# A change to a kernel

A Trainium2 kernel in raw Bass. Each change is traced through the code before it is run; then its result is given, and at the end why.

## The inputs

From the reference program:

~~~python
D_MODEL = 1024
BATCH = 1
SEQ = 256
DEPTH = 2
HEAD_DIM = 64
SCALE = HEAD_DIM ** -0.5
ROPE_THETA = 10000.0
NORM_EPS = 1e-5
BAND = 128
A_HEADS = 8
A_KV_HEADS = 2
A_GROUP = A_HEADS // A_KV_HEADS
CMP_BLOCK = 32
CMP_STRIDE = 16
CMP_HIDDEN = 256
SEL_BLOCK = 64
SEL_TOPK = 16
NSA_WINDOW = 512
NSA_QBLOCK = 64
N_BRANCH = 3
B_HEADS = 8
B_KV_HEADS = 2
B_GROUP = B_HEADS // B_KV_HEADS
B_WINDOW = 128
C_HEADS = 16
C_PATTERNS = ((128, 1), (512, 4), (2048, 16))
A_Q = A_HEADS * HEAD_DIM
A_KV = A_KV_HEADS * HEAD_DIM
A_GATES = A_HEADS * N_BRANCH
B_Q = B_HEADS * HEAD_DIM
B_KV = B_KV_HEADS * HEAD_DIM
EVEN_IN = A_Q + 6 * A_KV + A_GATES + B_Q + 2 * B_KV
EVEN_MIX = A_Q + B_Q
ODD_IN = 3 * C_HEADS * HEAD_DIM
ODD_MIX = C_HEADS * HEAD_DIM
FFN_HIDDEN = -(-8 * D_MODEL // (3 * 256)) * 256
N_EVEN = (DEPTH + 1) // 2
N_ODD = DEPTH // 2
D_HEAD = 64
GRID_W = 64
Q_BLOCK = 128
RMS_EPS = 1e-6
H_A = D_MODEL // (2 * D_HEAD)
WIN_R = 8
WIN_C = 16
H_B = D_MODEL // (2 * D_HEAD)
def setup_inputs(seed=0):
    out = dict(first_inputs(seed))
    for name, value in second_inputs(seed + 1).items():
        if name != "x":
            out[name + "_2"] = value
    return out
def setup_inputs(seed=0):
    import zlib
    import numpy as np
    out = dict(_drawn_inputs(seed))
    spreads = {}
    factors = {'attn_norm': 4.511,
     'final_norm': 2.747,
     'cmp_pe_k': 8.0,
     'cmp_pe_v': 7.512,
     'sinks': 6.771,
     'gq_a_2': 6.423,
     'gk_a_2': 6.609,
     'rpb_a_2': 3.394,
     'gq_b_2': 8.0,
     'gk_b_2': 8.0,
     'g_cq_2': 8.0,
     'g_ckv_2': 5.942,
     'gq_c_2': 8.0,
     'gk_c_2': 8.0,
     'gq_d_2': 13.576,
     'lam_q1_2': 36.768,
     'lam_k1_2': 64.0,
     'lam_q2_2': 2.699,
     'lam_k2_2': 37.957,
     'gk_d_2': 4.001,
     'g_sub_d_2': 8.0}
    for name, (base, spread) in spreads.items():
        noise = np.random.default_rng([zlib.crc32(name.encode()), seed]).standard_normal(out[name].shape)
        drawn = base * np.exp(spread * noise) if base else spread * noise
        out[name] = __import__('jax').numpy.asarray(drawn.astype(out[name].dtype))
    for name, factor in factors.items():
        out[name] = (out[name] * factor).astype(out[name].dtype)
    return out
~~~

## The kernel

This version passes the check below. Parts that the changes do not touch are left out, as marked.

~~~python
import numpy as np
import concourse.bass as bass
from concourse import mybir
from contextlib import ExitStack
F32 = mybir.dt.float32
F32R = mybir.dt.float32r
BF16 = mybir.dt.bfloat16
ALU = mybir.AluOpType
ACT = mybir.ActivationFunctionType
AX = mybir.AxisListType
P = 128
T = 256
NT = T // P
D = 1024
KT = D // P
HD = 64
# ... lines 17 to 21 left out
MLA_D = 96
# ... lines 23 to 45 left out
    def projection(name, which=None):
# ... lines 47 to 91 left out
BANK = {d: 2 * (d % 2) for d in range(_d)}
# ... lines 93 to 129 left out
DVE_0 = [("KS",), ("D", 3), ("lo", 2, 1), ("lo", 2, 2), ("BT", 1), ("lo", 2, 3), ("D", 4), ("BT", 0), ("X", 0, 0),
# ... lines 131 to 135 left out
         ("SC", 5, 0), ("X", 6, 0), ("X", 6, 1), ("RQ", 0), ("SC", 5, 1), ("RK",), ("SC", 6, 0), ("X", 7, 0),
         ("X", 7, 1), ("ML", 0), ("D", 8), ("SC", 6, 1), ("ML", 1), ("SC", 7, 0), ("X", 8, 0), ("X", 8, 1),
         ("RQ", 1), ("SC", 7, 1), ("X", 9, 0), ("SC", 8, 0), ("X", 9, 1), ("SC", 8, 1), ("lo", 5, 1), ("X", 10, 0),
         ("X", 10, 1), ("SC", 9, 0), ("ML", 2), ("SC", 9, 1), ("ML", 3), ("X", 11, 0), ("X", 11, 1), ("SC", 10, 0),
         ("ML", 4), ("SC", 10, 1), ("SC", 11, 0), ("SC", 11, 1), ("ML", 5), ("lo", 5, 2), ("ML", 6), ("lo", 5, 3),
# ... lines 141 to 171 left out
DVE_1 = [("lo", 2, 0), ("lo", 2, 1), ("take", 0), ("lo", 2, 2), ("ROT", 0), ("take", 1), ("ROT", 1), ("lo", 2, 3),
         ("lo", 3, 0), ("lo", 3, 1), ("X", 0, 0), ("lo", 3, 2), ("X", 0, 1), ("take", 2), ("D", 5), ("D", 1),
         ("lo", 3, 3), ("X", 1, 0), ("SC", 0, 0), ("lo", 4, 0), ("lo", 4, 1), ("SC", 0, 1), ("X", 1, 1),
         ("lo", 4, 2), ("SC", 1, 0), ("SC", 1, 1), ("lo", 4, 3), ("take", 3), ("X", 2, 0), ("X", 2, 1), ("ROT", 3),
         ("X", 3, 0), ("X", 3, 1), ("SC", 2, 0), ("lo", 5, 0), ("SC", 2, 1), ("SC", 3, 0), ("lo", 5, 1),
         ("SC", 3, 1), ("take", 4), ("ROT", 4), ("ML", 0), ("lo", 5, 2), ("lo", 5, 3), ("X", 4, 0), ("X", 4, 1),
         ("D", 3), ("ML", 1), ("ML", 2), ("SC", 4, 0), ("X", 5, 0), ("D", 7), ("X", 5, 1), ("SC", 4, 1),
         ("lo", 6, 0), ("X", 6, 0), ("X", 6, 1), ("SC", 5, 0), ("SC", 5, 1), ("SC", 6, 0), ("take", 5), ("X", 7, 0),
         ("SC", 6, 1), ("X", 7, 1), ("ML", 3), ("lo", 6, 1), ("SC", 7, 0), ("SC", 7, 1), ("lo", 6, 2), ("ML", 4),
# ... lines 181 to 206 left out
DVE_2 = [("RD",), ("GT",), ("lo", 2, 0), ("take", 0), ("lo", 2, 1), ("RED", "qa"), ("lo", 2, 2), ("lo", 2, 3), ("take", 1),
         ("SCL", "qa"), ("lo", 3, 0), ("lo", 3, 1), ("lo", 3, 2), ("RED", "ka"), ("take", 2), ("SCL", "ka"),
         ("lo", 3, 3), ("lo", 4, 0), ("lo", 4, 1), ("lo", 5, 0), ("X", 0, 0), ("X", 0, 1), ("lo", 5, 1), ("take", 3),
         ("D", 1), ("X", 1, 0), ("X", 1, 1), ("RED", "qb"), ("SC", 0, 0), ("D", 3), ("SC", 0, 1), ("take", 4),
         ("lo", 5, 2), ("X", 2, 0), ("RED", "kb"), ("lo", 5, 3), ("SC", 1, 0), ("SC", 1, 1), ("SCL", "kb"),
         ("ROT", "kb", 0), ("X", 2, 1), ("SCL", "qb"), ("lo", 6, 0), ("lo", 6, 1), ("gt", 5), ("ROT", "qb", 0),
         ("ROT", "qb", 1), ("X", 3, 0), ("SC", 2, 0), ("X", 3, 1), ("SC", 2, 1), ("lo", 6, 2), ("X", 4, 0),
         ("lo", 6, 3), ("SC", 3, 0), ("X", 4, 1), ("SC", 3, 1), ("GM", 0), ("gt", 6), ("lo", 7, 0), ("SC", 4, 0),
         ("X", 5, 0), ("X", 5, 1), ("D", 5), ("SC", 4, 1), ("MP", 0), ("lo", 7, 1), ("SC", 5, 0), ("MP", 1),
         ("X", 6, 0), ("ML", 0), ("ML", 1), ("X", 6, 1), ("SC", 5, 1), ("lo", 7, 2), ("SC", 6, 0), ("MP", 2),
         ("MP", 3), ("X", 7, 0), ("X", 7, 1), ("ML", 2), ("SC", 6, 1), ("ML", 3), ("GM", 1), ("MP", 4), ("MP", 5), ("SC", 7, 0),
         ("SC", 7, 1), ("ML", 4), ("ML", 5), ("lo", 7, 3), ("MP", 6), ("MP", 7), ("ML", 6), ("ML", 7), ("lo", 8, 0),
# ... lines 219 to 237 left out
ACT_3 = [("take", 0), ("hi", 2, 0), ("LAMX",), ("hi", 2, 1), ("hi", 2, 2), ("hi", 2, 3), ("hi", 3, 0), ("hi", 3, 1),
         ("take", 1), ("SQ", "qd"), ("hi", 4, 0), ("LH", 0), ("hi", 5, 0), ("hi", 5, 1), ("hi", 5, 2), ("take", 2),
         ("SQ", "kd"), ("LH", 1), ("hi", 5, 3), ("take", 3), ("take", 4), ("SQ", "qc"), ("D", 0), ("hi", 6, 0),
         ("SQ", "kc"), ("hi", 6, 1), ("D", 2), ("E", 0, 0), ("E", 0, 1), ("hi", 6, 2), ("take", 5), ("C", 0, 1),
         ("hi", 6, 3), ("hi", 7, 0), ("E", 1, 0), ("E", 1, 1), ("E", 2, 0), ("hi", 7, 1), ("D", 6), ("OD", 0),
         ("E", 2, 1), ("D", 4), ("gt", 6, 0), ("hi", 7, 2), ("C", 1, 1), ("E", 3, 0), ("D", 8), ("E", 3, 1),
         ("hi", 7, 3), ("D", 10), ("hi", 8, 0), ("E", 4, 0), ("C", 2, 1), ("hi", 8, 1), ("E", 4, 1), ("hi", 8, 2),
         ("OD", 1), ("hi", 8, 3), ("OD", 2), ("C", 3, 1), ("E", 5, 0), ("E", 5, 1), ("C", 4, 0), ("hi", 9, 0),
         ("hi", 9, 1), ("C", 4, 1), ("OD", 3), ("E", 6, 0), ("gt", 7, 0), ("E", 6, 1), ("SILU",), ("C", 5, 0),
         ("C", 5, 1), ("E", 7, 0), ("E", 7, 1), ("C", 6, 0), ("C", 6, 1), ("OH", 0), ("C", 7, 0), ("MH", 4),
         ("OH", 1), ("C", 7, 1), ("MH", 5), ("MH", 6), ("hi", 9, 2), ("MH", 7), ("hi", 9, 3)]
DVE_3 = [("GT",), ("take", 0), ("LAMD",), ("lo", 2, 0), ("LS",), ("lo", 2, 1), ("lo", 2, 2), ("LSC",), ("lo", 2, 3),
         ("take", 1), ("LAMS",), ("lo", 3, 0), ("lo", 3, 1), ("RED", "qd"), ("LL", 0), ("lo", 4, 0), ("lo", 5, 0),
         ("SCL", "qd"), ("lo", 5, 1), ("take", 2), ("ROT", "qd"), ("RED", "kd"), ("lo", 5, 2), ("LL", 1),
# ... lines 252 to 259 stand in the diff
         ("X", 7, 1), ("ODG",), ("MP", 4), ("ON", 0), ("SC", 7, 0), ("ON", 1), ("SC", 7, 1), ("OL", 0), ("MP", 5), ("ML", 4),
         ("OL", 1), ("lo", 8, 1), ("lo", 8, 2), ("MP", 6), ("ML", 5), ("lo", 8, 3), ("lo", 9, 0), ("ML", 6),
         ("MP", 7), ("ML", 7), ("lo", 9, 1), ("lo", 9, 2), ("lo", 9, 3)]
POOL_3 = [("POW", "lora"), ("POW", "qd"), ("POW", "kd"), ("POW", "kc"), ("POW", "qc"), ("ODP",)]
number("norm6", range(4))
for _kind, *_at in PE_3:
    if _kind == "F":
        number("lora", _at)
# ... lines 268 to 277 left out
for _name, _n in [("ident", 128), ("gain0", KT), ("gain4", KT), ("gain5", KT), ("masks", 1152), ("cmask", 32), ("rope", 256), ("rope_q", 256), ("rope_ax", 256),
                  ("rope_mla", 128), ("rope_part", 64), ("fold", 64)]:
# ... lines 280 to 283 left out
for _name, _n in [("gq_a_2", 64), ("gk_a_2", 64), ("gq_b_2", 64), ("gk_b_2", 64), ("g_cq_2", 256), ("g_ckv_2", 128),
                  ("gq_c_2", 96), ("gk_c_2", 96), ("gq_d_2", 64), ("gk_d_2", 64), ("sinks", 8), ("lam_q1_2", 64),
# ... lines 286 to 289 left out
def net(nc, a, out):
    ctx = ExitStack()
    sems = {}
    def sem(name):
        if name not in sems:
            sems[name] = ctx.enter_context(nc.semaphore(name))
        return sems[name]
    BASE = 16896
    cursor = [BASE]
    def place(name, shape, dtype=F32, at=None):
        size = 2 if dtype == BF16 else 4
        for n in shape[1:]:
            size *= n
        where = cursor[0] if at is None else at
        t = nc.alloc_sbuf_tensor_at(name, shape, dtype, offset=where)
# ... lines 305 to 317 left out
    gtab = place("gtab", [P, NT, 4, HD])
# ... lines 319 to 323 left out
    small = place("small", [P, 736])
# ... lines 325 to 329 left out
    tmp = place("tmp", [P, 1536])
# ... lines 331 to 353 left out
    rope, rope_q, rope_ax = rt("rope", HD), rt("rope_q", HD), rt("rope_ax", HD)
    rope_mla, rope_part = rt("rope_mla", 32), rt("rope_part", 16)
    cmask = tab("cmask").rearrange("p (t c) -> p t c", t=NT)
    masks = tab("masks").rearrange("p (m c) -> p m c", m=3)
    gain = lambda n: gains[:, GAIN[n][0]:GAIN[n][0] + GAIN[n][1]]
    sinks = gain("sinks")
    zw = lambda w: z[:, 0:NT * w].rearrange("p (t n) -> p t n", t=NT)
    z0, z1, z2, z3 = zw(2072), zw(3072), zw(2304), zw(1952)
    gT = z[:, 4608:6656].rearrange("p (k t) -> p k t", k=KT)
    heads = lambda ap, w=HD: ap.rearrange("p t (h d) -> p t h d", d=w)
    kd = extra[:, 0:2560].rearrange("p (t h c d) -> p t h c d", t=NT, h=10, c=2)
# ... lines 365 to 372 left out
    lo_kv = extra[:, 1536:3584].rearrange("p (t n) -> p t n", t=NT)
    kcat = hA[:, :, 0:768].rearrange("p t (h d) -> p t h d", d=MLA_D)
    h1v = hA[:, 0, 512:1024].rearrange("p (f u h c) -> p f u h c", f=2, u=2, h=4)
    h1 = tmp[:, 1024:1280]
    sig = tmp[:, 1280:1408]
# ... lines 378 to 384 left out
    tm = lambda h, w=HD: tmp[:, 0:NT * h * w].rearrange("p (t h d) -> p t h d", t=NT, h=h)
# ... lines 386 to 388 left out
    tmp_kb = tmp[:, 1024:1280].rearrange("p (t h d) -> p t h d", t=NT, h=2)
    tmp_heads = lambda ap: tm(ap.shape[2], ap.shape[3])
    bc = lambda ap, shape: ap.to_broadcast(shape)
    ss, ms, rstd = small[:, 0:4], small[:, 4:6], small[:, 6:8]
    halfs = small[:, 8:72]
    hss, hrs = small[:, 72:136], small[:, 136:200]
    lora_ss, lora_rs = small[:, 248:252], small[:, 252:256]
    gates = small[:, 200:248].rearrange("p (t h b) -> p t h b", t=NT, h=8)
    esink = small[:, 280:296].rearrange("p (h t) -> p h t", t=NT)
    lam = small[:, 296:300]
    cm, cden, cfac = small[:, 300:316], small[:, 316:332], small[:, 332:348]
# ... lines 400 to 405 stand in the diff
    h1k = small[:, 604:664].rearrange("p (f n) -> p f n", f=2)
    kcT = small[:, 664:694]
    H1, KC, VC = OB + 1, 0, 64
    NORM_ORDER = {0: 0, 1: 1, 2: 2, 3: 3, 5: 4, 6: 5}
    NORM_EVENTS = {"ss": 4, "ms": 2, "rstd": 2, "h": 4}
    def norm_sem(what, k):
        return sem(f"norm4_{what}" if k == 4 else f"norm_{what}")
# ... lines 413 to 428 left out
    def unit_parts(n):
        name, c, k0, ks, w = UNITS[n]
        s = w_raw[:, n % RING, 0:ks * w].rearrange("p (k n) -> p k n", k=ks)
        rows = slice(k0 * P, (k0 + ks) * P)
        if name[:2] == "gu":
            src = a["w_gate_up"][int(name[2])][rows].rearrange("(k p) n -> p k n", p=P)
# ... lines 435 to 438 left out
        src = a[name][0][rows].rearrange("(k p) n -> p k n", p=P)
# ... lines 440 to 449 left out
    PREP = {
# ... lines 451 to 456 left out
        "prep3": [("qd", i) for i in range(4)] + [("kd", i) for i in range(4)]
        + [("qc", i) for i in range(8)] + [("kc", i) for i in range(8)],
    }
    BLOCK = {s: {key: n for n, key in enumerate(blocks)} for s, blocks in PREP.items()}
    def source(kind, i, t):
# ... lines 462 to 466 left out
        w, buf, lo = {"qp": (P, z0, 0), "qr": (P, hA, 0), "bq": (P, z0, 1304), "q": (P, z1, 0), "k": (P, z1, 1024),
                      "qa": (P, z2, 0), "ka": (P, z2, 512), "qb": (P, z2, 1536), "qd": (P, z3, 416),
                      "kd": (P, z3, 928), "qc": (MLA_D, lo_q, 0), "kc": (MLA_D, hA, 0)}[kind]
        return buf[:, t, lo + i * w:lo + (i + 1) * w]
    def pair_row(stage, kind, h):
        lo = HD * (h % 2)
        return reg[lo:lo + HD, BLOCK[stage][kind, h // 2], :]
    def dup_row(stage, kind, h, like):
        lo = HD * (like % 2)
        return reg[lo:lo + HD, BLOCK[stage][kind, h], :]
# ... lines 477 to 483 left out
    def instances(stage):
        out = []
        if stage == "attn0":
            for q, br, odd in ((q, br, odd) for q, br in BRANCHES_0 for odd in range(2)):
                    h = 2 * q + odd
                    kk, vlo = (("ks", 896), ("kw", 1152))[br]
                    out.append(dict(q=pair_row("prep0", "qr", h), k=dup_row("prep0", kk, h // 4, h),
                                    bias=mask_rows(0), v=(z0, vlo + HD * (h // 4), HD), causal=True, half=h % 2,
                                    pair=h // 2, first=br == 0, last=False, gate=(h, br + 1)))
            for h in range(8):
                out.append(dict(q=pair_row("prep0", "bq", h), k=dup_row("prep0", "bk", h // 4, h),
                                bias=mask_rows(1), v=(z0, 1944 + HD * (h // 4), HD), causal=True, half=h % 2,
                                pair=4 + h // 2, first=True, last=True, sink=h))
        if stage == "attn1":
            for h in range(16):
                out.append(dict(q=pair_row("prep1", "q", h), k=pair_row("prep1", "k", h), bias=mask_rows(2),
                                v=(z1, 2048 + HD * h, HD), causal=True, half=h % 2, pair=h // 2, first=True,
                                last=True))
        if stage == "attn2":
            for h in range(8):
                out.append(dict(q=pair_row("prep2", "qa", h), k=pair_row("prep2", "ka", h), bias=bias_rows(h),
                                v=(z2, 1024 + HD * h, HD), causal=False, half=h % 2, pair=h // 2, first=True,
                                last=True))
            for h in range(8):
                out.append(dict(q=pair_row("prep2", "qb", h), k=dup_row("prep2", "kb", h // 4, h), bias=None,
                                v=(z2, 2176 + HD * (h // 4), HD), causal=False, half=h % 2, pair=4 + h // 2,
                                first=True, last=True))
        if stage == "attn3":
            for h in range(8):
                out.append(dict(q=pair_row("prep3", "qd", h), k=pair_row("prep3", "kd", h), bias=None,
                                v=(z3, 1440 + P * (h // 2), P), causal=False, half=0, pair=h // 2,
                                first=True, last=True, lam=h % 2 == 1, diff=True))
            for h in range(8):
                out.append(dict(q=reg[0:MLA_D, BLOCK["prep3"]["qc", h], :], k=reg[0:MLA_D, BLOCK["prep3"]["kc", h], :],
                                bias=None, v=(lo_kv, P * h + HD, HD), causal=False, half=h % 2, pair=4 + h // 2,
# ... lines 519 to 559 left out
               6: ("w_in_o_2", 4), 7: ("w_in_o_2", 5), 8: ("w_out_o_2", 0), 9: ("w_out_o_2", 1)}
    DENSE_3 = {0: (DENSE["w_in_o_2"],), 1: (DENSE["w_in_o_2"] + 1,), 2: (DENSE["w_in_o_2"] + 2,),
               3: (DENSE["w_cq_b_2"], DENSE["w_cq_b_2"] + 1), 4: (DENSE["w_ckv_b_2"], DENSE["w_ckv_b_2"] + 1),
               5: (DENSE["w_in_o_2b"],)}
    def unit_3(c, k):
        return FIRST[CHUNK_3[c]] + k
    def dest_3(c):
        if c in (3, 4):
# ... lines 568 to 574 stand in the diff
        flat = reg[:, b:b + n // T, :].rearrange("p b t -> p (b t)")
        return flat.rearrange("p (t h d) -> p t h d", t=NT, d=w)
    def heads_of(name):
        return {"qd": heads(z3[:, :, 416:928]), "kd": heads(z3[:, :, 928:1440]), "qc": heads(lo_q, MLA_D), "kc": kcat}[name]
    def turned(stage, j):
        return j | 1 if INST[stage][j].get("diff") else j
    def product_of(stage, p):
# ... lines 582 to 584 left out
        lo = 1024 if stage == "attn2" else 0
        return tmp[:, lo + (p % 2) * T:lo + (p % 2) * T + T]
# ... lines 587 to 600 left out
    def _(sp):
# ... lines 602 to 613 left out
        for c in range(2):
            for t in range(NT):
                sp.wait_ge(acc_free[t], DENSE["w_out_o_2"] + c + 1)
                cols = slice(c * 512, c * 512 + 512)
                sp.dma_start(out[0, t * P:(t + 1) * P, cols], x[:, t, cols]).then_inc(sem("stored"), 16)
        sp.wait_ge(sem("stored"), 64)
    @block.gpsimd
    def _(pool):
        g = nc.gpsimd
        chain = [0]
        def link(ins):
            chain[0] += 1
            ins.then_inc(sem("pool_chain"), 1)
            pool.wait_ge(sem("pool_chain"), chain[0])
# ... lines 628 to 647 left out
        for t in range(NT):
            pool.wait_ge(acc_free[t], DENSE["w_in_e"] + 2)
            src = z0[:, t, 512:768].rearrange("p (h d) -> p h d", d=HD)
            for c in range(2):
                ins = g.tensor_copy(kd[:, t, 0:4, c, :], src)
# ... lines 653 to 659 left out
        for part, heads_ in enumerate((range(EARLY), range(EARLY, 8))):
            for half in range(2):
                for u in range(6):
                    dr = u - 2 - half
                    src = bass.AP(rp.tensor, rp.offset + 15 * 31 * heads_[0] + (dr + 7) * 31 + 15 - 63,
                                  [[1, 64], [15 * 31, len(heads_)], [1, 64]])
                    pool.dma_start(bias_parts[part][64 * half:64 * half + 64, :, u, :], src)\
                        .then_inc(sem("bias_in"), 16)
                    n_bias += 16
        def window(h):
            for half in range(2):
                part = bias_parts[h >= EARLY][64 * half:64 * half + 64, h - EARLY * (h >= EARLY)]
# ... lines 672 to 677 left out
            pool.sem_inc(sem("bias_ready"), 1)
# ... lines 679 to 689 left out
        for what, at in POOL_2:
# ... lines 691 to 704 left out
    def _(act):
# ... lines 706 to 717 left out
        def load_gain(k, wait, dst=None):
# ... lines 719 to 722 left out
            act.dma_start(gb[:, :] if dst is None else dst, src.partition_broadcast(P))\
               .then_inc(sem(f"gain{k}_in"), 16)
        def square(k, t, c, ready, count):
            act.wait_ge(ready, count)
            cols = slice(c * 512, c * 512 + 512)
            n.activation(hA[:, t, cols], x[:, t, cols], ACT.Square, scale=D ** -0.5,
                         accum_out=ss[:, 2 * t + c:2 * t + c + 1]).then_inc(norm_sem("ss", k), 1)
# ... lines 730 to 746 left out
        def drain(stage, fills):
            for k in fills:
                f = FILL[stage, k]
                if f % 2 == 0:
                    act.wait_ge(t_filled, f + 1)
                    rows = MLA_D if stage == "prep3" and k >= 4 else P
                    n.activation(reg[0:rows, 2 * k:2 * k + 2, :].rearrange("p b t -> p (b t)"),
                                 ps[0:rows, TB, :], ACT.Copy).then_inc(t_drained[0], 1)
        def take(name, c, dst, dense=None, done=None):
# ... lines 756 to 762 left out
            n.activation(dst[0][:, 0, lo:lo + w], ps[:, BANK[d], 0:w], ACT.Copy, scale=factor).then_inc(acc_free[0], 1)
# ... lines 764 to 792 left out
        def mix_high(stage, e):
# ... lines 794 to 797 left out
            elif stage == "attn3" and p - PAIR0[stage] < 4:
# ... lines 799 to 801 left out
                n.activation(od_sq_pair[:, k, :], ps[:, OB + p % 2, 0:T], ACT.Square).then_inc(mix_hi, 1)
# ... lines 803 to 811 left out
        def square_0(t):
            act.wait_ge(sem(f"x{t}_in"), 16)
            for c in range(2):
                cols = slice(c * 512, c * 512 + 512)
                n.activation(prob[:, 2 + c, :], x[:, t, cols], ACT.Square, scale=D ** -0.5,
                             accum_out=ss[:, 2 * t + c:2 * t + c + 1]).then_inc(norm_sem("ss", 0), 1)
# ... lines 818 to 833 left out
        def exponents(stage, j):
# ... lines 835 to 840 left out
            n.activation(prob[:, i % 4, 0:w], src[:, 0:w], ACT.Exp, bias=negm[:, i, 0:1], scale=sign,
                         accum_out=den[:, i, 0:1])
            n.activation(prob[:, i % 4, 256:512], src[:, 256:512], ACT.Exp, bias=negm[:, i, 1:2], scale=sign,
                         accum_out=den[:, i, 1:2]).then_inc(exp_ready, 1)
# ... lines 845 to 862 left out
        def compressed_values():
# ... lines 864 to 867 left out
            n.activation(kcT, ps[:, b, KC:KC + 2 * CMP], ACT.Copy, scale=SCALE).then_inc(sem("kc_sb"), 1)
# ... lines 869 to 872 left out
        def heads_0():
            for what, *at in ACT_0:
# ... lines 875 to 880 left out
                elif what == "GEXP":
                    for t in range(NT):
                        act.wait_ge(acc_free[t], DENSE["w_in_e"] + 3)
                    n.activation(small[:, 200:248].rearrange("p (t n) -> p t n", t=2), z0[:, :, 1280:1304], ACT.Exp,
                                 scale=-1.0).then_inc(sem("gate_exp"), 1)
# ... lines 886 to 892 left out
                elif what == "HX":
                    act.wait_ge(t_filled, FILL["HT", 0] + 1)
                    n.activation(sig, ps[:, TB + FILL["HT", 0] % 2, 0:128], ACT.Exp, scale=-1.0).then_inc(sem("h1_exp"), 1)
# ... lines 896 to 946 left out
        def square_final(t, c):
            act.wait_ge(acc_free[t], DENSE["down1"] + c + 1)
            n.activation(prob[:, 2 * t + c, :], x[:, t, c * 512:c * 512 + 512], ACT.Square, scale=D ** -0.5,
                         accum_out=ss[:, 2 * t + c:2 * t + c + 1]).then_inc(norm_sem("ss", 4), 1)
        def square_gained(t, c):
            act.wait_ge(sem("x_gained"), 2 * t + c + 1)
            n.activation(probT[:, 2 * t + c, :], hA[:, t, c * 512:c * 512 + 512], ACT.Square, scale=D ** -0.5,
                         accum_out=ss_final[:, 2 * t + c:2 * t + c + 1]).then_inc(norm_sem("ss", 5), 1)
        def tokens_final(t):
# ... lines 956 to 958 left out
            for c in range(2):
                cols = slice(c * 512, c * 512 + 512)
                n.activation(x[:, t, cols], hA[:, t, cols], ACT.Copy, scale=rstd_final[:, t:t + 1])\
# ... lines 962 to 978 left out
        def squares(name, src, count):
            act.wait_ge(sem(name + "_in"), 1)
            n.activation(tmp_heads(src), src, ACT.Square).then_inc(sem(name + "_sq"), 1)
# ... lines 982 to 984 left out
        def squares_2(name):
# ... lines 986 to 992 left out
            n.activation(dst, src, ACT.Square).then_inc(sem(name + "_sq"), 1)
# ... lines 994 to 1003 left out
        def heads_2():
            for what, *at in ACT_2:
# ... lines 1006 to 1019 left out
                elif what == "RR":
                    act.wait_ge(sem("factor_sum"), 1)
                    n.activation(rstd_row, ps[:, OB + 1, 0:T], ACT.Copy, scale=0.5).then_inc(sem("factor_row"), 1)
# ... lines 1023 to 1036 left out
            for d, buf, lo, w in dest_3(c):
                n.activation(buf[:, 0, lo:lo + w], ps[:, BANK[d], 0:w], ACT.Copy).then_inc(acc_free[0], 1)
        def squares_3(name):
            if name == "kc":
                act.wait_ge(sem("kcat"), 1)
                act.wait_ge(sem("qd_ms"), 1)
                act.wait_ge(sem("kd_ms"), 1)
            else:
# ... lines 1045 to 1051 stand in the diff
            act.wait_ge(t_filled, f + 1)
            n.activation(reg[0:rows, 2 * k:2 * k + 2, :].rearrange("p b t -> p (b t)"), ps[0:rows, TB + f % 2, :],
                         ACT.Copy).then_inc(t_drained[f % 2], 1)
        def heads_3():
            for what, *at in ACT_3:
                if what == "hi":
                    split(unit_3(*at) + 1)
                elif what == "take":
# ... lines 1060 to 1067 left out
                                 ps[:, TB + f % 2, :], ACT.Copy).then_inc(sem("lora_hi"), 1)
                elif what == "SQ":
                    squares_3(at[0])
                elif what == "D":
                    drain_3(at[0])
                elif what == "E":
                    exponents("attn3", 2 * at[0] + at[1])
                elif what == "C":
# ... lines 1076 to 1082 stand in the diff
                    c = at[0] - 6
                    act.wait_ge(units_used, LAST[CHUNK_3[at[0]]])
                    n.activation(gT[:, 4 * c:4 * c + 2, :].rearrange("p b t -> p (b t)"),
                                 ps[:, BANK[DENSE["gate_o"]], :], ACT.Copy).then_inc(acc_free[0], 1)
                elif what == "SILU":
                    for t in range(NT):
                        act.wait_ge(acc_free[t], DENSE["gate_o"] + 2)
# ... lines 1090 to 1101 left out
    def _(dve):
# ... lines 1103 to 1105 left out
        def link(ins):
            chain[0] += 1
            ins.then_inc(sem("dve_chain"), 1)
            dve.wait_ge(sem("dve_chain"), chain[0])
        def signal(ins, name, k=1):
# ... lines 1111 to 1121 left out
        def stats(k, t, eps, pieces):
            dve.wait_ge(norm_sem("ss", k), norm_at("ss", k) + pieces)
            v.scalar_tensor_tensor(out=ms[:, t:t + 1], in0=ss[:, 2 * t:2 * t + 1], scalar=eps,
                                   in1=ss[:, 2 * t + 1:2 * t + 2], op0=ALU.add, op1=ALU.add)\
             .then_inc(norm_sem("ms", k), 1)
        def scale(k, t, q, dst=None, g=None):
            dve.wait_ge(norm_sem("rstd", k), norm_at("rstd", k) + t + 1)
            if t == 0 and q == 0:
                dve.wait_ge(sem(f"gain{k}_in"), 16)
            cols = slice(q * 512, q * 512 + 512)
            v.scalar_tensor_tensor(out=(hA if dst is None else dst)[:, t, cols], in0=x[:, t, cols],
                                   scalar=rstd[:, t:t + 1], in1=(gb if g is None else g)[:, cols],
# ... lines 1134 to 1139 left out
        def gained(k, fill, column):
# ... lines 1141 to 1145 left out
            v.tensor_tensor(raw_block(k, fill), ps[:, TB + f % 2, :].rearrange("p (b t) -> p b t", b=4),
                            bc(column[:, kt:kt + 4].unsqueeze(2), [P, 4, P]), ALU.mult).then_inc(t_drained[f % 2], 1)
# ... lines 1148 to 1151 left out
        def norm_first(k, eps, pieces):
            stats(k, 0, eps, pieces)
            scale(k, 0, 0)
            scale(k, 0, 1)
        def norm_second(k, eps):
            stats(k, 1, eps, 4)
            for q in range(2):
                scale(k, 1, q)
# ... lines 1160 to 1162 left out
        def drain(stage, fills):
            for k in fills:
                f = FILL[stage, k]
                if f % 2:
                    dve.wait_ge(t_filled, f + 1)
                    rows = MLA_D if stage == "prep3" and k >= 4 else P
                    v.tensor_copy(reg[0:rows, 2 * k:2 * k + 2, :].rearrange("p b t -> p (b t)"),
                                  ps[0:rows, TB + 1, :]).then_inc(t_drained[1], 1)
# ... lines 1171 to 1187 left out
        def add(name, t, c):
# ... lines 1189 to 1191 left out
            cols = slice(c * 512, c * 512 + 512)
            v.tensor_tensor(x[:, t, cols], x[:, t, cols], ps[:, BANK[d] + t, :], ALU.add)\
# ... lines 1194 to 1246 left out
        def masked(stage, j):
# ... lines 1248 to 1253 left out
            for t in range(NT):
                w = P * (t + 1) if it["causal"] else T
                cols = slice(256 * t, 256 * t + w)
# ... lines 1257 to 1292 left out
        def rope_1(c):
# ... lines 1294 to 1297 left out
            dve.sem_inc(sem("qk1_ready"), 1)
# ... lines 1299 to 1338 left out
        dve.sem_inc(sem("q0_ready"), 1)
# ... lines 1340 to 1379 left out
        def keys_0(chunks, at, row, ready):
            wait_taken("w_in_e", chunks)
            rotate(heads(z0[:, :, at:at + P]), [kd[:, :, row:row + 2, 0, :], kd[:, :, row:row + 2, 1, :]], rope, 2, 32)
            dve.sem_inc(sem(ready), 1)
        def queries_0(k):
# ... lines 1385 to 1387 left out
            dve.sem_inc(sem("bq_ready"), 1)
        def maximum_0(p, h):
# ... lines 1390 to 1394 left out
            elif h:
# ... lines 1396 to 1398 left out
                dve.sem_inc(max_ready, 2)
                v.tensor_tensor(esink[:, k:k + 2, :], negm[:, i:i + 2, :],
                                bc(sinks[:, k:k + 2].unsqueeze(2), [P, 2, 2]), ALU.add).then_inc(sem("sink_shift"), 1)
# ... lines 1402 to 1434 left out
        def compressed_scores():
            cs = cexp.rearrange("p (u t h o c) -> p u t h o c", u=2, t=2, h=2, o=2)
            for odd in range(2):
# ... lines 1438 to 1440 left out
                for u in range(2):
                    ins = v.tensor_tensor(cs[:, u, :, :, odd, :], sc[:, u, :, :, 0:CMP],
                                          bc(cmask[:, :, 0:CMP].unsqueeze(2), [P, 2, 2, CMP]), ALU.add)
# ... lines 1444 to 1446 left out
            link(v.tensor_reduce(out=cm, in_=ce, axis=AX.X, op=ALU.max))
            link(v.tensor_scalar(cm, cm, NEG / 2, None, ALU.max))
            signal(v.tensor_tensor(ce, ce, bc(cm.unsqueeze(2), [P, 16, CMP]), ALU.subtract), "cmp_shift")
        def compressed_probs():
            dve.wait_ge(sem("cmp_exp"), 1)
            link(v.tensor_reduce(out=cden, in_=ce, axis=AX.X, op=ALU.add))
# ... lines 1453 to 1459 left out
            signal(v.tensor_tensor(pcmp.rearrange("p u t h c -> p (u t h) c")[:, :, 0:CMP], ce,
                                   bc(cfac.unsqueeze(2), [P, 16, CMP]), ALU.mult), "pcmp")
        def heads_0():
            for what, *at in DVE_0:
# ... lines 1464 to 1475 left out
                elif what == "SC":
# ... lines 1477 to 1494 left out
        def projection_out(name, index, k, eps):
            split(LAST[name, 1] + AHEAD)
            dve.wait_ge(units_used, LAST[name, 0])
            for t in range(NT):
                add(name, t, 0)
            dve.wait_ge(sem("out_first"), index)
            add(name, 0, 1)
# ... lines 1502 to 1507 left out
            add(name, 1, 1)
# ... lines 1509 to 1524 left out
        def tokens_gained(t):
            if t == 0:
                dve.wait_ge(sem("gain4_in"), 16)
            for c in range(2):
                cols = slice(c * 512, c * 512 + 512)
                v.tensor_tensor(hA[:, t, cols], x[:, t, cols], gb[:, cols], ALU.mult).then_inc(sem("x_gained"), 1)
        def stats_both(t):
            dve.wait_ge(norm_sem("ss", 4), 2 * t + 2)
            link(v.scalar_tensor_tensor(out=ms_final[:, t:t + 1], in0=ss[:, 2 * t:2 * t + 1], scalar=EPS_1,
                                        in1=ss[:, 2 * t + 1:2 * t + 2], op0=ALU.add, op1=ALU.add))
            dve.sem_inc(norm_sem("ms", 4), 1)
            dve.wait_ge(norm_sem("ss", 5), norm_at("ss", 5) + 2 * t + 2)
            link(v.scalar_tensor_tensor(out=ms_both[:, t:t + 1], in0=ms_final[:, t:t + 1], scalar=EPS_2,
                                        in1=ss_final[:, 2 * t:2 * t + 1], op0=ALU.mult, op1=ALU.add))
            v.tensor_tensor(ms[:, t:t + 1], ms_both[:, t:t + 1], ss_final[:, 2 * t + 1:2 * t + 2], ALU.add)\
# ... lines 1540 to 1548 left out
        tokens_gained(1)
        gained(5, 2, gain5)
        gained(5, 3, gain5)
        low_raw(5, 2)
        low_raw(5, 3)
        stats_both(1)
        def head_stats(name, at, H, w, src):
            dve.sem_inc(sem(name + "_in"), 1)
# ... lines 1557 to 1564 stand in the diff
            dve.wait_ge(sem(name + "_rstd"), 1)
            r_ = hrs[:, at:at + NT * H].rearrange("p (t h) -> p t h", t=NT)
            link(v.tensor_tensor(src, src, bc(r_.unsqueeze(3), [P, NT, H, w]), ALU.mult))
            if g is not None:
                for t in range(NT):
                    ins = v.tensor_tensor(src[:, t], src[:, t], bc(g.unsqueeze(1), [P, H, w]), ALU.mult)
                link(ins)
        def gain_tables(c, s, table_, g, half, blocks, scale):
            w = 2 * half * blocks
            dst_c, dst_s = gtab[:, :, c, :], gtab[:, :, s, :]
            v.tensor_tensor(dst_c, table_[:, :, 0, :], bc(g[:, 0:w].unsqueeze(1), [P, NT, w]), ALU.mult)
            for b in range(blocks):
                for h in range(2):
                    o, i = b * 2 * half + h * half, b * 2 * half + (1 - h) * half
                    ins = v.tensor_tensor(dst_s[:, :, o:o + half], table_[:, :, 1, o:o + half],
                                          bc(g[:, i:i + half].unsqueeze(1), [P, NT, half]), ALU.mult)
            link(ins)
            if scale != 1.0:
                v.tensor_scalar(dst_c, dst_c, scale, None, ALU.mult)
                link(v.tensor_scalar(dst_s, dst_s, scale, None, ALU.mult))
        def rotate_axial(src, dst, c, s, H):
            cos, sin = gtab[:, :, c, :], gtab[:, :, s, :]
            t_ = tm(H).rearrange("p t h (b c) -> p t h b c", b=4)
            s_ = src.rearrange("p t h (b c) -> p t h b c", b=4)
            for b in range(4):
                ins = v.tensor_tensor(t_[:, :, :, b, :], s_[:, :, :, b ^ 1, :],
                                      bc(sin[:, :, 16 * b:16 * b + 16].unsqueeze(2), [P, NT, H, 16]), ALU.mult)
            link(ins)
            link(v.tensor_tensor(src, src, bc(cos.unsqueeze(2), [P, NT, H, HD]), ALU.mult))
            for d_ in dst:
                link(v.tensor_tensor(d_, src, tm(H), ALU.add))
# ... lines 1596 to 1603 left out
        def scale_2(name):
            if name == "qa":
                head_scale("qa", 0, 8, HD, qa, gain("gq_a_2"))
                dve.sem_inc(sem("qa_ready"), 1)
            elif name == "ka":
                head_scale("ka", 16, 8, HD, ka, gain("gk_a_2"))
                dve.sem_inc(sem("ka_ready"), 1)
            elif name == "qb":
                head_scale("qb", 32, 8, HD, qb)
            else:
                head_scale("kb", 48, 2, HD, kb)
        def rotate_2(name, k):
            if name == "qb":
                half = qb[:, :, 4 * k:4 * k + 4, :]
                rotate_axial(half, [half], 0, 1, 4)
                dve.sem_inc(sem("qb_ready"), 1)
            else:
                rotate_axial(kb, [kb_dup[:, :, :, 0, :], kb_dup[:, :, :, 1, :]], 2, 3, 2)
                dve.sem_inc(sem("kb_ready"), 1)
        def heads_2():
            for what, *at in DVE_2:
# ... lines 1625 to 1628 left out
                elif what == "RED":
                    lo, H, sq = {"qa": (0, 8, tmp_heads(qa)), "ka": (16, 8, tmp_heads(ka)), "qb": (32, 8, tmp_heads(qb)),
                                 "kb": (48, 2, tmp_kb)}[at[0]]
                    head_sums(at[0], lo, H, HD, sq)
                    if at[0] == "qa":
                        link(v.tensor_scalar(gain("gq_a_2"), gain("gq_a_2"), SCALE, None, ALU.mult))
                elif what == "GT":
                    gain_tables(0, 1, rope_ax, gain("gq_b_2"), 16, 2, SCALE)
                    gain_tables(2, 3, rope_ax, gain("gk_b_2"), 16, 2, 1.0)
                elif what == "SCL":
                    scale_2(at[0])
                elif what == "ROT":
# ... lines 1641 to 1645 left out
                elif what == "SC":
                    scaled("attn2", *at)
                elif what == "GM":
                    dve.wait_ge(sem("gates2_tanh"), at[0] + 1)
                    g = 4 * at[0]
                    v.scalar_tensor_tensor(out=gT[:, g:g + 4, :], in0=gate_tanh[:, g:g + 4, :], scalar=1.0,
                                           in1=gT[:, g:g + 4, :], op0=ALU.add, op1=ALU.mult)\
                     .then_inc(sem("gates2_ready"), 1)
                elif what == "gt":
                    dve.wait_ge(units_used, LAST["w_in_e_2", at[0]])
                    dve.wait_ge(sem("factor_row"), 1)
                    for b in range(2):
                        g = 4 * (at[0] - 5) + 2 * b
                        sums = ps[:, BANK[DENSE["gate_e"]] + b, :].rearrange("p (k t) -> p k t", k=2)
                        v.tensor_tensor(gT[:, g:g + 2, :], sums, bc(rstd_row.unsqueeze(1), [P, 2, T]), ALU.mult)\
# ... lines 1661 to 1673 left out
        def lora_stats():
            for t in range(NT):
                dve.wait_ge(acc_free[t], DENSE["w_in_o_2"] + 1)
            for t in range(NT):
                for k, (lo, w) in enumerate(((0, 256), (256, 128))):
                    link(v.tensor_tensor_reduce(out=tmp[:, 0:w], in0=z3[:, t, lo:lo + w], in1=z3[:, t, lo:lo + w],
                                                scale=1.0 / w, scalar=0.0, op0=ALU.mult, op1=ALU.add,
                                                accum_out=lora_ss[:, 2 * t + k:2 * t + k + 1]))
            signal(v.tensor_scalar(lora_ss, lora_ss, EPS_2, None, ALU.add), "lora_ms")
        def lora_scale():
            dve.wait_ge(sem("lora_rstd"), 1)
            for t in range(NT):
                for k, (lo, w, gn) in enumerate(((0, 256, "g_cq_2"), (256, 128, "g_ckv_2"))):
                    ins = v.scalar_tensor_tensor(out=z3[:, t, lo:lo + w], in0=z3[:, t, lo:lo + w],
                                                 scalar=lora_rs[:, 2 * t + k:2 * t + k + 1], in1=gain(gn),
                                                 op0=ALU.mult, op1=ALU.mult)
            signal(ins, "lora_ready")
        def lambda_dots():
            for k in range(2):
                link(v.tensor_tensor_reduce(out=tmp[:, 0:HD], in0=gain(f"lam_q{k + 1}_2"), in1=gain(f"lam_k{k + 1}_2"),
                                            scale=1.0, scalar=0.0, op0=ALU.mult, op1=ALU.add,
                                            accum_out=ldot[:, k:k + 1]))
            dve.sem_inc(sem("lam_dots"), 1)
        def lambda_out():
            dve.wait_ge(sem("lam_exp"), 1)
            link(v.tensor_tensor(lam[:, 3:4], lam[:, 1:2], lam[:, 0:1], ALU.subtract))
            link(v.tensor_scalar(lam[:, 2:3], lam[:, 3:4], -LAM_INIT, None, ALU.add))
        def gains_3():
# ... lines 1702 to 1721 stand in the diff
                ins = v.tensor_tensor(src[:, t], src[:, t], bc(gain(f"g{name[0]}_c_2").unsqueeze(1), [P, 8, MLA_D]),
# ... lines 1723 to 1729 stand in the diff
        def drain_3(k):
            f = FILL["prep3", k]
            rows = MLA_D if k >= 4 else P
            dve.wait_ge(t_filled, f + 1)
            v.tensor_copy(reg[0:rows, 2 * k:2 * k + 2, :].rearrange("p b t -> p (b t)"), ps[0:rows, TB + f % 2, :])\
             .then_inc(t_drained[f % 2], 1)
        def heads_3():
            for what, *at in DVE_3:
# ... lines 1738 to 1748 left out
                    lambda_out()
                elif what == "GT":
                    gains_3()
                elif what == "LL":
                    f, two = FILL["lora", at[0]], slice(2 * at[0], 2 * at[0] + 2)
                    dve.wait_ge(sem("lora_hi"), at[0] + 1)
                    v.tensor_tensor(lr_lo[:, two, :].rearrange("p b t -> p (b t)"), ps[:, TB + f % 2, :],
# ... lines 1756 to 1762 stand in the diff
                    gain_3(at[0])
                elif what == "ROT":
                    rotate_3(at[0])
                elif what == "KCAT":
                    keys_c()
                elif what == "D":
                    drain_3(at[0])
                elif what == "X":
                    maximum("attn3", 2 * at[0] + at[1])
                elif what == "SC":
                    scaled("attn3", *at)
                elif what == "gt":
# ... lines 1775 to 1778 left out
                elif what == "ODMS":
                    dve.wait_ge(sem("od_sum"), 1)
                    v.tensor_scalar(od_rstd, ps[:, SUM, 0:8], 1.0 / P, EPS_2, ALU.mult, ALU.add)\
                     .then_inc(sem("od_ms"), 1)
                elif what == "DG":
                    dve.wait_ge(sem("od_rstd"), 1)
                    for hf in range(2):
                        v.tensor_tensor(od_sq[:, hf, :].rearrange("p (k c) -> p k c", c=P),
                                        bc(ident.unsqueeze(1), [P, 4, P]),
                                        bc(od_rstd[:, 4 * hf:4 * hf + 4].unsqueeze(2), [P, 4, P]), ALU.mult)\
# ... lines 1789 to 1813 left out
    def _(pe):
# ... lines 1815 to 1821 left out
        def transpose_blocks(stage, fills):
            for k in fills:
                f = FILL[stage, k]
                open_fill(f)
                for b, (kind, i) in enumerate(PREP[stage][2 * k:2 * k + 2]):
                    for t in range(NT):
                        src = source(kind, i, t)
                        ins = m.transpose(ps[0:src.shape[1], TB + f % 2, b * T + t * P:b * T + t * P + P], src, ident)
# ... lines 1830 to 1905 left out
        def gate_unit(name, c, dense, k):
# ... lines 1907 to 1913 left out
            for b in range(4):
                o = ps[:, BANK[dense] + b // 2, T * (b % 2):T * (b % 2) + T]
                cols = slice(b * P, b * P + P)
# ... lines 1917 to 1924 left out
        def ffn(layer):
# ... lines 1926 to 1941 left out
            for c in range(1, FT // 2):
# ... lines 1943 to 1946 left out
                for u in range(FIRST[f"gu{layer}", c], LAST[f"gu{layer}", c]):
                    pe.wait_ge(lo_ready, SPLIT[u])
                    wh, wl = halves(u)
                    for i in range(2):
                        for gate in range(2):
                            bank = GU_BANKS[c % 2][i] + gate
                            both = ps[:, bank, :].rearrange("p (s t) -> p s t", s=2)
                            cols = slice(256 * gate + P * i, 256 * gate + P * i + P)
# ... lines 1955 to 1970 left out
            def down(j, t, which=range(2)):
                u = FIRST[f"down{layer}", j]
                wh, wl = halves(u)
                for half in which:
                    cols = slice(half * 512, half * 512 + 512)
# ... lines 1976 to 1979 left out
            for half in range(2):
                pe.wait_ge(gu_summed, (layer + 1) * PAIRS - 1 + half)
# ... lines 1982 to 2018 left out
        def weighted(stage, j0):
# ... lines 2020 to 2029 left out
            for kt in range(NT):
                for j in used:
                    i, it, p = i0 + j, inst[j], inst_pair(stage, j)
                    buf, lo, w = it["v"]
                    rows = slice(64 * it["half"], 64 * it["half"] + w)
                    cols = slice(P, T) if kt and it["causal"] else slice(0, T)
# ... lines 2036 to 2311 left out
        def heads_3():
            for what, *at in PE_3:
# ... lines 2314 to 2317 left out
                elif what == "prep":
                    pe.wait_ge(sem(("qd", "kd", "qc", "qc", "kc", "kc")[at[0] // 2] + "_ready"), 1)
# ... lines 2320 to 2344 left out
def rotation(angles, signs, scale=1.0):
# ... lines 2346 to 2394 left out
~~~

## The check

Each version is built for the chip and then run in the instruction-level simulator with its race detector on. The run must end, and the outputs must be finite and agree with the reference within bounds. A version can fail by a data race, a semaphore race, a deadlock, NaN or inf, wrong values, a read of memory that it has not written, or a refusal by the build. The simulator fills memory that was never written with NaN and refuses most reads of bytes that still belong to an earlier tile. The race detector takes semaphore waits and drains, with what follows from them, as order. Queue order serves between TensorE's matmuls and transposes, except in the row-tile case below; on another engine it does not order a compute instruction's write after an earlier compute instruction's read, whatever the distance. It also counts as data races, when nothing orders them, two engines on one PSUM bank and 32-partition quadrant, reads included; two matmuls from different row tiles of one tiling mode into one bank and quadrant; and two Pool instructions in which different Q7 cores both read or both write the same 16 partitions, the cores being counted from each operand's start partition. A wait on an engine's compute instruction covers its earlier compute instructions. Most reads of SBUF or PSUM bytes last written under another tensor's name are refused, padding included.

## Change 1, to the kernel above

~~~diff
--- before.py
+++ after.py
@@ -252,8 +252,8 @@
          ("take", 3), ("D", 1), ("SCL", "kd"), ("take", 4), ("ROT", "kd"), ("KCAT",), ("lo", 5, 3), ("lo", 6, 0),
          ("RED", "kc"), ("RED", "qc"), ("X", 0, 0), ("X", 0, 1), ("SCL", "kc"), ("SC", 0, 0), ("D", 3), ("SC", 0, 1),
          ("take", 5), ("X", 1, 0), ("lo", 6, 1), ("SCL", "qc"), ("X", 1, 1), ("GN", "qc"), ("lo", 6, 2),
-         ("ROT", "qc"), ("X", 2, 0), ("lo", 6, 3), ("SC", 1, 0), ("X", 2, 1), ("SC", 1, 1), ("GN", "kc"),
-         ("gt", 6, 1), ("lo", 7, 0), ("ROT", "kc"), ("X", 3, 0), ("D", 5), ("X", 3, 1), ("SC", 2, 0), ("lo", 7, 1),
+         ("ROT", "qc"), ("X", 2, 0), ("lo", 6, 3), ("SC", 1, 0), ("X", 2, 1), ("SC", 1, 1),
+         ("gt", 6, 1), ("lo", 7, 0), ("X", 3, 0), ("D", 5), ("X", 3, 1), ("SC", 2, 0), ("lo", 7, 1),
          ("SC", 2, 1), ("D", 9), ("X", 4, 0), ("SC", 3, 0), ("SC", 3, 1), ("X", 4, 1), ("SC", 4, 0), ("lo", 7, 2),
          ("SC", 4, 1), ("X", 5, 0), ("lo", 7, 3), ("X", 5, 1), ("lo", 8, 0), ("SC", 5, 0), ("SC", 5, 1), ("X", 6, 0),
          ("X", 6, 1), ("gt", 7, 1), ("D", 7), ("D", 11), ("SC", 6, 0), ("ODMS",), ("SC", 6, 1), ("DG",), ("X", 7, 0),
@@ -400,6 +400,9 @@
     od_rstd = small[:, 696:704]
     cexp = small[:, 352:592]
     ss_final, ms_final, rstd_final, ms_both = small[:, 704:708], small[:, 708:710], small[:, 710:712], small[:, 712:714]
+    shared_ss = small[:, 200:202]
+    k_rope_mla = gtab[:, :, 0:2, 0:32]
+    k_rope_part = gtab[:, :, 0:2, 32:48]
     gate_tanh = hA[:, :, :].rearrange("p t (k n) -> p (t k) n", n=T)
     diag_row, rstd_row = tab("masks")[:, 0:T], tab("masks")[:, T:2 * T]
     nsink, ldot = small[:, 592:600], small[:, 600:602]
@@ -568,7 +571,7 @@
             buf, n = (lo_q, 768) if c == 3 else (lo_kv, 1024)
             return [(d, buf, lo, w) for d, (lo, w) in zip(DENSE_3[c], cut(0, n))]
         return [(DENSE_3[c][0], z3, *COLS["w_in_o_2"][0][3 if c == 5 else c])]
-    SQ_3 = {"qd": (16, 1024, HD), "kd": (20, 1024, HD), "qc": (8, 1536, MLA_D), "kc": (16, 1536, MLA_D)}
+    SQ_3 = {"qd": (16, 1024, HD), "kd": (20, 1024, HD), "qc": (8, 1536, MLA_D), "kc": (16, 1024, HD)}
     AT_3 = {"qd": 0, "kd": 16, "qc": 32, "kc": 48}
     def squares_of(name):
         b, n, w = SQ_3[name]
@@ -1045,7 +1048,8 @@
                 d = DENSE_3[{"qd": 1, "kd": 2, "qc": 3}[name]][-1]
                 for t in range(NT):
                     act.wait_ge(acc_free[t], d + 1)
-            n.activation(squares_of(name), heads_of(name), ACT.Square).then_inc(sem(name + "_sq"), 1)
+            n.activation(squares_of(name), heads_of(name)[:, :, :, 0:SQ_3[name][2]], ACT.Square)\
+             .then_inc(sem(name + "_sq"), 1)
         def drain_3(k):
             f = FILL["prep3", k]
             rows = MLA_D if k >= 4 else P
@@ -1076,7 +1080,7 @@
                     transposed("attn3", 2 * at[0] + at[1])
                 elif what == "OD":
                     if at[0] == 0:
-                        act.wait_ge(sem("kcat"), 1)
+                        act.wait_ge(sem("kcat"), 2)
                         act.wait_ge(t_filled, max(FILL["prep3", k] for k in range(4)) + 1)
                     mix_high("attn3", 2 * at[0] + 1)
                 elif what == "gt":
@@ -1557,8 +1561,10 @@
             head_sums(name, at, H, w, tmp_heads(src))
         def head_sums(name, at, H, w, sq):
             dve.wait_ge(sem(name + "_sq"), 1)
-            link(v.tensor_reduce(out=hss[:, at:at + NT * H].rearrange("p (t h) -> p t h", t=NT), in_=sq, axis=AX.X,
-                                 op=ALU.add))
+            sums = hss[:, at:at + NT * H].rearrange("p (t h) -> p t h", t=NT)
+            link(v.tensor_reduce(out=sums, in_=sq, axis=AX.X, op=ALU.add))
+            if name == "kc":
+                link(v.tensor_tensor(sums, sums, bc(shared_ss.unsqueeze(2), [P, NT, H]), ALU.add))
             signal(v.tensor_scalar(hss[:, at:at + NT * H], hss[:, at:at + NT * H], 1.0 / w, EPS_2, ALU.mult, ALU.add),
                    name + "_ms")
         def head_scale(name, at, H, w, src, g=None):
@@ -1702,20 +1708,44 @@
             link(v.tensor_scalar(gain("gq_c_2"), gain("gq_c_2"), float(MLA_D) ** -0.5, None, ALU.mult))
             link(v.tensor_scalar(gain("gq_d_2"), gain("gq_d_2"), SCALE, None, ALU.mult))
             link(v.tensor_scalar(gsub[:, :], gsub[:, :], 1.0 - LAM_INIT, None, ALU.mult))
+            for q_, k_, table_, rows, cols, turn in (("gq_c_2", "gk_c_2", rope_mla, k_rope_mla, slice(0, 64), 64),
+                                                     ("gq_d_2", "gk_d_2", rope_part, k_rope_part, slice(16, 64), 0)):
+                v.tensor_tensor(gain(q_)[:, cols], gain(q_)[:, cols], gain(k_)[:, cols], ALU.mult)
+                half = rows.shape[3] // 2
+                g = gain(k_)[:, turn:turn + 2 * half]
+                v.tensor_tensor(rows[:, :, 0, :], table_[:, :, 0, :], bc(g.unsqueeze(1), [P, NT, 2 * half]), ALU.mult)
+                for h in range(2):
+                    ins = v.tensor_tensor(rows[:, :, 1, h * half:h * half + half], table_[:, :, 1, h * half:h * half + half],
+                                          bc(g[:, (1 - h) * half:(2 - h) * half].unsqueeze(1), [P, NT, half]), ALU.mult)
+                link(ins)
         def take_3(c):
             for d, buf, lo, w in dest_3(c):
                 take(d, buf, lo, w, LAST[CHUNK_3[c]] if c else LAST["w_in_o_2", 0])
         def keys_c():
             for t in range(NT):
                 dve.wait_ge(acc_free[t], DENSE["w_ckv_b_2"] + 2)
-            v.tensor_copy(kcat[:, :, :, 0:64], lo_kv.rearrange("p t (h d) -> p t h d", d=128)[:, :, :, 0:64])
-            link(v.tensor_copy(kcat[:, :, :, 64:96], bc(z3[:, :, 384:416].unsqueeze(2), [P, NT, 8, 32])))
+            v.tensor_copy(kcat[:, :, :, 0:64], lo_kv.rearrange("p t (h d) -> p t h d", d=128)[:, :, :, 0:64])\
+             .then_inc(sem("kcat"), 1)
+            shared = z3[:, :, 384:416]
+            for t in range(NT):
+                link(v.tensor_tensor_reduce(out=tmp[:, 0:32], in0=shared[:, t, :], in1=shared[:, t, :], scale=1.0,
+                                            scalar=0.0, op0=ALU.mult, op1=ALU.add, accum_out=shared_ss[:, t:t + 1]))
+            turned_ = tmp[:, 0:64].rearrange("p (t d) -> p t d", t=NT)
+            for h in range(2):
+                ins = v.tensor_tensor(turned_[:, :, 16 * h:16 * h + 16], shared[:, :, 16 - 16 * h:32 - 16 * h],
+                                      k_rope_mla[:, :, 1, 16 * h:16 * h + 16], ALU.mult)
+            link(ins)
+            link(v.tensor_tensor(shared, shared, k_rope_mla[:, :, 0, :], ALU.mult))
+            link(v.tensor_tensor(kcat[:, :, :, 64:96], bc(shared.unsqueeze(2), [P, NT, 8, 32]),
+                                 bc(turned_.unsqueeze(2), [P, NT, 8, 32]), ALU.add))
             dve.sem_inc(sem("kcat"), 1)
         def scale_3(name):
             if name in ("qd", "kd"):
-                head_scale(name, AT_3[name], 8, HD, heads_of(name), gain(f"g{name[0]}_d_2"))
+                head_scale(name, AT_3[name], 8, HD, heads_of(name), gain("gq_d_2") if name == "qd" else None)
             else:
                 head_scale(name, AT_3[name], 8, MLA_D, heads_of(name))
+                if name == "kc":
+                    dve.sem_inc(sem("kc_ready"), 1)
         def gain_3(name):
             src = heads_of(name)
             for t in range(NT):
@@ -1723,7 +1753,7 @@
                                       ALU.mult)
             link(ins)
         def rotate_3(name):
-            lo, w, table_ = (0, 16, rope_part) if name in ("qd", "kd") else (64, 32, rope_mla)
+            lo, w, table_ = {"qd": (0, 16, rope_part), "kd": (0, 16, k_rope_part), "qc": (64, 32, rope_mla)}[name]
             src = heads_of(name)[:, :, :, lo:lo + w]
             rotate(src, [src], table_, 8, w // 2)
             dve.sem_inc(sem(name + "_ready"), 1)
@@ -1756,7 +1786,7 @@
                                     lr_hi[:, two, :].rearrange("p b t -> p (b t)").bitcast(F32), ALU.subtract)\
                      .then_inc(t_drained[f % 2], 1)
                 elif what == "RED":
-                    head_sums(at[0], AT_3[at[0]], 8, SQ_3[at[0]][2], squares_of(at[0]))
+                    head_sums(at[0], AT_3[at[0]], 8, MLA_D if at[0] == "kc" else SQ_3[at[0]][2], squares_of(at[0]))
                 elif what == "SCL":
                     scale_3(at[0])
                 elif what == "GN":
~~~

### Trace

**Step 1. Inventory.**
- DVE_3: `("GN", "kc")` and `("ROT", "kc")` leave the vector list.
- New names: `shared_ss = small[:, 200:202]`, `k_rope_mla` (gtab rows 0:2, columns 0:32) and `k_rope_part` (columns 32:48).
- SQ_3: kc becomes (16, 1024, 64), four reg blocks instead of six.
- `squares_3`: the input is cut to the width in SQ_3.
- OD 0 waits for `kcat` 2.
- `head_sums`: kc adds `shared_ss`.
- `gains_3`: k gains fold into q gains and into two rope tables in gtab.
- `keys_c`: the copy increments `kcat`; sum of squares and rotation of the shared 32 columns follow, using tmp and z3 in place, then a second increment.
- `scale_3`: kd has no gain; kc raises `kc_ready`.
- `rotate_3`: kd takes `k_rope_part`, kc is gone.
- RED: kc divides by 96.

**Step 2. Algebra of the gains.** For c, columns 0:64 are never rotated, so `gain(q_)[:, cols] * gain(k_)[:, cols]` on q gives the same dot product. Columns 64:96 keep the q gain on q. The k gain sits in `rows[:, :, 0, :]` (cos times g). `rows[:, :, 1, ...]` holds sin times the other half's g: for h=0, g[16:32]; for h=1, g[0:16]. `turned_` for h=0 reads `shared[:, :, 16:32]`, for h=1 `shared[:, :, 0:16]`. Data half and gain half agree. For d, turn is 0, half is 8 and q takes the k gain in 16:64 only. The q scale links come before the fold, so each scale enters once. The reciprocal norm is one number per token and head, so applying it after the rotation changes nothing.

**Step 3. Is the norm of kc still over 96 values?** Squares cover 64 columns. `shared_ss[:, t]` is the sum over 32 raw columns with scale 1.0, taken before `shared` is multiplied in place. RED passes `MLA_D`, so the sum is divided by 96. The two parts add to the former value. For qc, `SQ_3["qc"][2]` is 96; for qd and kd it is 64.

**Step 4. Hazards inside `gains_3`.** The preceding scalings are linked. The q fold writes q columns only; the table instructions read gain k and tables and write gtab, so none needs the fold's result. `link(ins)` waits on the last of them, which under the check covers the earlier ones. Shapes: rows[:, :, 0, :] is [P, 2, 32], then [P, 2, 16]; the tables of 128 and 64 columns are 2·2·32 and 2·2·16. Columns 0:32 and 32:48 of gtab are disjoint. gtab's visible earlier readers are the vector instructions of `gain_tables` and `rotate_axial`, each group ending in a `link`. The wait for the table and gain loads is in lines left out; it cannot be judged here, though `gains_3` reads the gains tensor at its first line as before.

**Step 5. Chain inside `keys_c`.** The copy to kcat 0:64 carries `kcat` to 1. Two `tensor_tensor_reduce` instructions write tmp[0:32], each linked, so their output overlap is ordered. The two `turned_` writes cover tmp[0:64] and end in `link(ins)`, so the in-place write of `shared` cannot overtake their reads. That write is linked, then the add reads `shared` and tmp and is linked, then `sem_inc`. VectorE read-after-write needs a wait, as the Trainium skill's "VectorE: DVE Perf Modes" says; each such pair here has one.

**Step 6. Could the two kcat increments race?** The first belongs to the copy. The second is issued after waits on later vector instructions, which cover the copy. Value 1 therefore means the copy; value 2 means everything. ScalarE's `squares_3("kc")` waits for 1 and reads kcat columns 0:64; the vector write still under way touches 64:96 of each head of 96. Strides 96 and lengths 64 and 32 never meet. OD 0 waits for 2, after the last read of z3 384:416.

**Step 7. Square buffers.** kc uses reg blocks 16 to 19, n = 2·8·64 = 1024. qd's squares were there; `qd_ms` is waited for, and that signal follows the linked reduction. kd holds 20 to 23 and is no longer touched. qc is at 8 to 13. Drains of kc fills write blocks 16 to 23 only after `t_filled`, whose transposes wait for `kc_ready`, after `kc_rstd` and therefore after the reduction. The earlier `kc_ready` still orders the buffer.

**Step 8. `kc_ready` moved from ROT to SCL.** `head_scale` with g=None ends its kcat write in `link`, then `sem_inc` follows. kcat columns 64:96 were rotated and linked in KCAT. The `kc_sq` wait in RED precedes the in-place scaling, so ScalarE's read of kcat is over. Could a kc transpose now depend on qc by accident? The prep tuple waits for `qc_ready` on entries 4 to 7 and `kc_ready` on 8 to 11, independently. The unchanged POOL_3 order, kc then qc, also matches RED.

**Step 9. tmp and small.** `ROT kd` comes before KCAT; the body of `rotate` is left out, so its final link cannot be read. The visible stage 3 users, `lora_stats` and `lambda_dots`, link their tmp writes. `product_of` for attn3 uses tmp[0:512], but its products follow attention. small 200:202 belonged to `gates`, used in block 0; hrs ends at 200 (136+64), so there is no overlap. `shared_ss` is written for both t before RED kc reads it, linked, and under the same tensor name.

**Step 10. Operand legality.** `shared_ss.unsqueeze(2)` goes to [P, 2, 8]. The kcat add has three operands of three free dimensions, all in SBUF from partition 0. The Square input has strides 1024, 96 and 1, also three free dimensions, and its output is contiguous. `rotate` gets a gtab slice [P, 2, 2, 16], the same shape as `rope_part`.

**Step 11. Deadlock.** KCAT needs no new signal. OD 0's second count comes from the same entry as the first, long before ODMS. RED kc waits for `kc_sq`, which needs `kcat` 1, `qd_ms` and `kd_ms`, all raised earlier in DVE_3.

**Step 12. Weighing.** No fault appears in the printed lines. The riskiest new access is the rotated write of kcat 64:96 while ScalarE squares 0:64; the disjoint columns close it. The remaining doubt is the hidden body of `rotate` and the hidden load waits. The forecast is a pass.

Verdict before the run: it passes the check (chance of passing: 85 in 100).

### Result

The version passed the check.

## Why change 1 passed

A near version failed with a data race:

~~~text
RaceCondition: Single-core race (core 0)
READ(hA_66) without proper synchronization with prior op WRITE(hA_66) which is DVE instruction #1026, but this READ is only synchronized with DVE instructions through #1025.
Prior Instruction I-4435 : DVE TensorCopy wait:S[acc_free_1]>=35 out=[dt.float32@hA_66_set:[[2048, 128], [1024, 2], [96, 8], [1, 64]]] in=[dt.float32@extra_68_set+1536:[[3584, 128], [128, 16], [1, 64]]] 
Current Instruction I-2436 : ACT Activation wait:S[kd_ms]>=1 out=[dt.float32@reg_69_set+4096:[[6144, 128], [1, 1024]]] in=[dt.float32@hA_66_set:[[2048, 128], [1024, 2], [96, 8], [1, 64]], 0, 1, 0] func=ActivationFunctionType.Square  update:S[kc_sq]++1
~~~

From that version to this one:

~~~diff
--- before.py
+++ after.py
@@ -1081,5 +1081,5 @@
                 elif what == "OD":
                     if at[0] == 0:
-                        act.wait_ge(sem("kcat"), 1)
+                        act.wait_ge(sem("kcat"), 2)
                         act.wait_ge(t_filled, max(FILL["prep3", k] for k in range(4)) + 1)
                     mix_high("attn3", 2 * at[0] + 1)
@@ -1725,6 +1725,6 @@
             for t in range(NT):
                 dve.wait_ge(acc_free[t], DENSE["w_ckv_b_2"] + 2)
-            v.tensor_copy(kcat[:, :, :, 0:64], lo_kv.rearrange("p t (h d) -> p t h d", d=128)[:, :, :, 0:64])
-            dve.sem_inc(sem("kcat"), 1)
+            v.tensor_copy(kcat[:, :, :, 0:64], lo_kv.rearrange("p t (h d) -> p t h d", d=128)[:, :, :, 0:64])\
+             .then_inc(sem("kcat"), 1)
             shared = z3[:, :, 384:416]
             for t in range(NT):
@@ -1739,4 +1739,5 @@
             link(v.tensor_tensor(kcat[:, :, :, 64:96], bc(shared.unsqueeze(2), [P, NT, 8, 32]),
                                  bc(turned_.unsqueeze(2), [P, NT, 8, 32]), ALU.add))
+            dve.sem_inc(sem("kcat"), 1)
         def scale_3(name):
             if name in ("qd", "kd"):
~~~

The place most easily broken was the early release of ScalarE's kc squares. `squares_3("kc")` waits for `kcat` at 1, then reads kcat 0:64, which the `tensor_copy` in `keys_c` has just written. That copy has no `link`. What makes value 1 mean "copy finished" is `.then_inc(sem("kcat"), 1)` attached to the copy itself.

In the near version a bare `dve.sem_inc(sem("kcat"), 1)` followed the copy. The message names the pair: DVE TensorCopy I-4435, instruction #1026, writing [2, 8, 64] of hA, and ACT Square I-2436 reading the same pattern, synchronized only through #1025. So the increment covered the instruction before the copy and not the copy.

The deciding rule is in the Trainium skill's PSUM page: an increment by a sequencer-only instruction waits for dispatch, not completion, so it belongs on the producing instruction. The message agrees.

The bare increment that this change adds on `kc_ready`, and the bare one that is now the second on `kcat`, stand after a `link`, whose wait has already covered the write. While the squares read 0:64, the later kcat write touches only 64:96 of each 96-wide head.

On a chip. No chip run of this version is shown, and a pass in the simulator leaves that open.

The trace in hindsight. The forecast was right. Step 6 decided it: "The first belongs to the copy", so value 1 means a finished copy; step 5 traced the links behind the rest. Neither step said that a bare `sem_inc` after the unlinked copy would fail, and step 12 ranked the 64:96 write as riskiest, while the near version broke on 0:64. Recounted: 2·8·64 = 1024 squares fill blocks 16 to 19, and the message's `reg_69_set+4096` is 16·256. Steps 4 and 9 rested on left-out lines, the load waits and the body of `rotate`; the pass settles both doubts for the simulator only.

To carry over. When a change lets another engine start after one unlinked VectorE instruction, check that the semaphore increment is attached to that instruction or to a later VectorE compute instruction, or that a wait on its completion or an explicit drain stands before a bare `sem_inc`.
